# A change to a kernel

A Trainium2 kernel in raw Bass. Each change is traced through the code before it is run; then its result is given, and at the end why.

## The inputs

From the reference program:

~~~python
D_MODEL = 1024
BATCH = 1
SEQ = 256
DEPTH = 1
SB_WIDTH = D_MODEL // 2
SB_HEAD_DIM = 64
SB_HEADS = SB_WIDTH // SB_HEAD_DIM
SB_BLOCK = 128
HGRN_WIDTH = D_MODEL // 2
HGRN_HEAD_DIM = 128
HGRN_HEADS = HGRN_WIDTH // HGRN_HEAD_DIM
HGRN_CHUNK = 64
N_EXPERTS = 32
TOP_K = 4
D_FF = D_MODEL
SWIGLU_ALPHA = 1.702
SWIGLU_LIMIT = 7.0
EXPERT_BLOCK = 128
DEEPNORM_ALPHA = (2 * DEPTH) ** 0.25
DEEPNORM_BETA = (8 * DEPTH) ** -0.25
LN_EPS = 1e-5
RMS_EPS = 1e-6
IN_SPLITS = (SB_WIDTH, SB_WIDTH, SB_WIDTH, HGRN_WIDTH, HGRN_WIDTH, HGRN_WIDTH, HGRN_WIDTH, D_MODEL, D_MODEL)
IN_WIDTH = sum(IN_SPLITS)
GRID_W = 64
HEAD_DIM = 64
NA_HEADS = D_MODEL // 256
NA_WIDTH = NA_HEADS * HEAD_DIM
NA_KR_MAX = 8
NA_KC = 16
MLA_HEADS = D_MODEL // 128
MLA_NOPE = 64
MLA_ROPE = 32
MLA_V = 64
MLA_Q_RANK = 384
MLA_KV_RANK = 256
MLA_WIDTH = MLA_HEADS * MLA_V
ROPE_THETA = 10000.0
Q_BLOCK = 128
CONV_WIDTH = D_MODEL // 4
CONV_K = 3
D_MIX = NA_WIDTH + MLA_WIDTH + CONV_WIDTH
EPS = 1e-6
def setup_inputs(seed=0):
    out = dict(first_inputs(seed))
    for name, value in second_inputs(seed + 1).items():
        if name != "x":
            out[name + "_2"] = value
    return out
def setup_inputs(seed=0):
    import zlib
    import numpy as np
    out = dict(_drawn_inputs(seed))
    spreads = {}
    factors = {'hgrn_lb_logits': 8.0,
     'hgrn_norm_g': 6.514,
     'router_b': 6.779,
     'expert_b_up': 8.0,
     'expert_b_down': 8.0,
     'norm1_g_2': 3.602,
     'norm2_g_2': 3.8,
     'na_q_g_2': 8.0,
     'na_k_g_2': 8.0,
     'na_rpb_2': 8.0,
     'mla_q_a_g_2': 8.0,
     'mla_kv_a_g_2': 4.115,
     'mla_qn_g_2': 8.0,
     'mla_kn_g_2': 8.0,
     'mla_qr_g_2': 8.0,
     'mla_kr_g_2': 8.0,
     'conv_b_2': 64.0,
     'out_norm_g_2': 3.978}
    for name, (base, spread) in spreads.items():
        noise = np.random.default_rng([zlib.crc32(name.encode()), seed]).standard_normal(out[name].shape)
        drawn = base * np.exp(spread * noise) if base else spread * noise
        out[name] = __import__('jax').numpy.asarray(drawn.astype(out[name].dtype))
    for name, factor in factors.items():
        out[name] = (out[name] * factor).astype(out[name].dtype)
    return out
~~~

## The kernel

This version passes the check below. Parts that the changes do not touch are left out, as marked.

~~~python
from contextlib import ExitStack
import numpy as np
import concourse.bass as bass
from concourse import mybir
F32 = mybir.dt.float32
I32 = mybir.dt.int32
U32 = mybir.dt.uint32
R32 = mybir.dt.float32r
ALU = mybir.AluOpType
ACT = mybir.ActivationFunctionType
AX = mybir.AxisListType
P = 128
T = 256
TT = T // P
D = 1024
KD = D // P
CH = 256
SLOTS = 12
EARLY = 6
RING1 = 4
# ... lines 21 to 27 left out
E = 32
# ... lines 29 to 33 left out
PER = 12
# ... lines 35 to 38 left out
NA = 4
# ... lines 40 to 45 left out
ROWS, at = {}, 0
for name, n in (("lb", 8), ("hnorm", 4), ("convw", 6), ("convb", 2), ("onorm", 8), ("n1", 8), ("n2", 8),
                ("bada", 48), ("cqg", 3), ("ckvg", 2), ("naq", 1), ("nak", 1), ("c", 8), ("q96", 1), ("k96", 1)):
    ROWS[name] = at
    at += n
NROWS = at
SHIFT1, SCALE1, GATE1, SHIFT2, SCALE2, GATE2 = range(0, 48, 8)
# ... lines 53 to 55 left out
def act_copy(nc, out, x):
    return nc.scalar.activation(out, x, ACT.Copy)
# ... lines 58 to 61 left out
    def link(ins):
        c[1] += 1
        ins.then_inc(c[0], 1)
        eng.wait_ge(c[0], c[1])
# ... lines 66 to 68 left out
    def link(ins):
        c[0] += 1
        assert c[0] <= per
        ins.then_inc(sem, 1)
        eng.wait_ge(sem, base + c[0])
# ... lines 74 to 105 left out
def first_chunks(a):
# ... lines 107 to 109 left out
    for kind, c in FIRST:
# ... lines 111 to 113 left out
        else:
            w = tiled[{"in": "w_in", "ada": "w_ada_2", "out": "w_out"}[kind]]
            c = IN_ORDER[c] if kind == "in" else c
            out.append((w[:, :, c * CH:(c + 1) * CH], 8, CH))
    return out
def last_chunks(a):
# ... lines 120 to 122 left out
    for c0, n in ((768, CH), (1024, CH), (1280, 160), (0, CH), (256, CH)):
# ... lines 124 to 127 left out
    for c0 in (512, 1440, 1440 + CH, 1440 + 2 * CH):
        out.append((into[:, :, c0:c0 + CH], 8, CH))
    w = a["w_out_2"][0].rearrange("(k p) n -> p k n", p=P)
    for c in range(4):
        out.append((w[:, :, c * CH:(c + 1) * CH], 8, CH))
    w = a["w_gu_2"][0].rearrange("(k p) n -> p k n", p=P)
    for c in range(F2 // CH):
        for half in (0, F2):
            out.append((w[:, :, half + c * CH:half + (c + 1) * CH], 8, CH))
    w = a["w_down_2"][0].rearrange("(j k p) n -> j p k n", p=P, k=2)
    for c in range(KF2 // 2):
        out.append((w[c], 2, 1024))
    return out
COLUMN = {0: 768, 1: 1024, 2: 1280, 3: 0, 4: 256, 8: 512}
BANK = {0: 0, 1: 1, 2: 2, 3: 3, 4: 0, 8: 1, 9: 2, 10: 3, 11: 7}
EVAC_BEFORE = {4: 1, 8: 2, 9: 3, 10: 4}
CONV_AT = 8
L_UQ = 5
L_UKV = 7
L_V = 8
L_CONV = 9
L_OUT = 12
L_GU = 16
L_DOWN = 38
N_LAST = 49
def slot_first(k, i, kt, n):
    kind, c = FIRST[i]
    return k.ring[:, OUT_SLOT + c if kind == "out" else i % RING1, 0:kt * n].rearrange("p (k n) -> p k n", k=kt)
def slot_last(k, i, kt, n):
    return k.ring[:, LATE[i % len(LATE)], 0:kt * n].rearrange("p (k n) -> p k n", k=kt)
def load_first(k, sp, lo, hi):
    for i in range(lo, min(hi, N_FIRST)):
        src, kt, n = k.first[i]
        if i >= RING1:
            kind, c = FIRST[i - RING1]
            if kind == "ada":
                sp.wait_ge(k.ada_step, c // 2 + 1)
            elif kind == "in":
                sp.wait_ge(k.w_low1, 2 * c + 2)
        kind = FIRST[i][0]
        sp.dma_start(slot_first(k, i, kt, n), src).then_inc(k.out_in if kind == "out" else k.first_in[i % RING1], 16)
def first_arrived(k, eng, kind, c):
# ... lines 170 to 172 left out
    else:
        eng.wait_ge(k.first_in[i % RING1], 16 * (i // RING1 + 1))
    _, kt, n = k.first[i]
    return slot_first(k, i, kt, n)
def high_half(nc, k, act, n):
    kind, c, half = SPLITS[n]
    w = first_arrived(k, act, kind, c).rearrange("p k n -> p (k n)")
    if n >= 4:
        act.wait_ge(k.half_used, n - 3)
    act_copy(nc, k.whi1[:, n % 4, :], w[:, half * 1024:(half + 1) * 1024]).then_inc(k.w_high1, 1)
def low_half(nc, k, dve, n):
    kind, c, half = SPLITS[n]
    i = FIRST.index((kind, c))
    _, kt, cols = k.first[i]
    w = slot_first(k, i, kt, cols).rearrange("p k n -> p (k n)")
    dve.wait_ge(k.w_high1, n + 1)
    nc.vector.tensor_tensor(k.wlo1[:, n % 4, :], w[:, half * 1024:(half + 1) * 1024],
                            k.whi1[:, n % 4, :].bitcast(F32), ALU.subtract).then_inc(k.w_low1, 1)
# ... lines 191 to 193 left out
PASSES = ((0, 0), (0, 1), (1, 0))
# ... lines 195 to 201 left out
        last = nc.tensor.matmul(k.ps[g:g + 32, 7, :].rearrange("p (s n) -> p s n", s=2),
                                k.cwin[:, q, 31 - pair:63 - pair], w[:, :, q, :], start=(pair == 0 and q < 4),
                                stop=(pair == N_ADA - 1 and q >= 4), skip_group_check=True)
# ... lines 205 to 208 left out
        last = nc.tensor.matmul(k.ps[:, 6, m * 32:(m + 1) * 32], k.ada_acc[:, m * P:(m + 1) * P], k.pick[:, :],
                                start=True, stop=True)
# ... lines 211 to 233 left out
def transpose_tokens(nc, k, out, x, first, n, wait=None):
    for t in range(TT):
        if wait is not None:
            wait(t)
        for j in range(n):
            last = nc.tensor.transpose(out[:, j * T + t * P:j * T + (t + 1) * P],
                                       x[:, t, (first + j) * P:(first + j + 1) * P], k.ident[:, :])
    return last
# ... lines 242 to 248 left out
def first_mix(nc, k, a):
    sem = k.sem
# ... lines 251 to 255 left out
    o_done, o_copied, on_ready, turned = (sem(n) for n in ("hg_out", "hg_copied", "hg_normed", "hg_turned"))
# ... lines 257 to 269 left out
    with k.ctx_block("first_mix") as blk:
        @blk.sync
        def _(sp):
            for half in range(2):
# ... lines 274 to 280 stand in the diff
            sp.dma_start(k.b_up[:, :], a["expert_b_up"][0]).then_inc(k.bias_in, 16)
            load_first(k, sp, RING1, FIRST.index(("branch", 0)) + RING1)
            for dst, src in k.broadcasts:
                sp.dma_start(dst, src).then_inc(k.bcast_in, 16)
        @blk.gpsimd
        def _(pool):
            link = chain(k, pool, "pool")
            link(nc.gpsimd.memset(k.ident[:, :], 0.0))
            nc.gpsimd.affine_select(out=k.ident[:, :], in_=k.ident[:, :], compare_op=ALU.not_equal, fill=1.0,
# ... lines 290 to 302 left out
            for l, n in enumerate(LEVELS):
# ... lines 304 to 314 left out
        def _(pe):
# ... lines 316 to 332 left out
            def z(g):
# ... lines 334 to 337 left out
                for b in range(2):
# ... lines 339 to 341 left out
                    last = nc.tensor.matmul(k.ps[:, bank, T:T + P], key[:, P:T], q[:, P:T], start=False, stop=False,
                                            skip_group_check=True)
                last.then_inc(z_done, 1)
            def keep_sums(g):
                pe.wait_ge(lk_ready, g + 1)
                for b in range(2):
                    bank, lk = pair[g % 2][b], k.lk[g % 2]
                    nc.tensor.matmul(k.ps[:, bank, 0:T], k.tri[:, :], lk[:, b, 0:T], start=False, stop=False,
                                     skip_group_check=True)
                    nc.tensor.matmul(k.ps[:, bank, P:T], k.ones[:, :], lk[:, b, T:T + P], start=False, stop=False,
                                     skip_group_check=True)
                    last = nc.tensor.matmul(k.ps[:, bank, T:T + P], k.tri[:, :], lk[:, b, T:T + P], start=False, stop=True,
                                            skip_group_check=True)
# ... lines 355 to 377 left out
            def chunk_half(i, half):
# ... lines 379 to 382 left out
                xs = (k.xhi, k.xlo)
# ... lines 384 to 403 left out
            for i in range(N_IN):
                for half in range(2):
# ... lines 406 to 434 left out
                    if at == (20, 1):
                        pe.wait_ge(on_ready, 1)
                        pe.wait_ge(o_evac, 3)
                        transpose_tokens(nc, k, k.flat[:, 1536:2560], k.on, 0, HEADS).then_inc(turned, 1)
# ... lines 439 to 441 left out
        def _(act):
            def evacuate(i):
# ... lines 444 to 449 left out
                elif c in (6, 7):
                    act_copy(nc, k.hq[:, j:j + 2, :], two)
# ... lines 452 to 454 left out
                elif c in (2, 3):
                    ins = act_copy(nc, k.sbk[:, j:j + 2, :], two)
                elif c in (4, 5):
                    ins = act_copy(nc, k.sbv[:, :, (c - 4) * CH:(c - 3) * CH], two)
                elif c in (10, 11):
                    ins = act_copy(nc, k.hgv[:, :, (c - 10) * CH:(c - 9) * CH], two)
                elif c in (12, 13):
                    ins = act_copy(nc, k.hgs[:, j:j + 2, :], two)
                else:
                    g = k.gates[:, 2 * (c - 14):2 * (c - 14) + 2, :]
                    ins = nc.scalar.activation(g, two, ACT.Sigmoid) if i >= 18 else act_copy(nc, g, two)
# ... lines 466 to 469 left out
            def logs(g):
# ... lines 471 to 473 left out
                link(nc.scalar.activation(el, el, ACT.Exp, scale=-1.0))
                nc.scalar.activation(el, el, ACT.Ln, bias=1.0).then_inc(l_ready, 1)
            def exps(g):
                act.wait_ge(arg_ready, g + 1)
                nc.scalar.activation(k.wt[g % 2], k.wt[g % 2], ACT.Exp).then_inc(e_ready, 1)
            def squares(t):
                act.wait_ge(o_done, t + 1)
# ... lines 481 to 493 stand in the diff
                    nc.scalar.activation(k.sgq[:, :, :], k.fbuf[:, :, :], ACT.Ln).then_inc(lb_lf_ready, 1)
                if i in (6, 7, 10, 11):
                    decays({6: 0, 7: 1, 10: 2, 11: 3}[i])
# ... lines 497 to 500 left out
            for i in range(N_IN):
                if i + 1 < N_IN:
                    high_half(nc, k, act, 2 * i + 2)
                    high_half(nc, k, act, 2 * i + 3)
                if i:
                    later(i - 1)
                if i == 1:
                    act.wait_ge(cols_ready, 2)
                    nc.scalar.activation(k.cact[:, :], k.cols[:, ROWS["c"]:ROWS["c"] + KD], ACT.Sigmoid)
                    nc.scalar.activation(lb, k.lb[:, 8:12], ACT.Sigmoid).then_inc(lb_lf_ready, 1)
                if i == 7:
                    act.wait_ge(rows_turned, 2)
                    act_copy(nc, k.bupT[:, :], hg)
# ... lines 514 to 517 left out
                if i == 18:
                    act.wait_ge(sums, 1)
                    nc.scalar.activation(root, ss, ACT.Sqrt, bias=k.eps[:, 1:2], scale=1.0 / P).then_inc(roots, 1)
# ... lines 521 to 523 left out
                if i == N_IN - 1:
                    act.wait_ge(k.ada_step, N_ADA)
                    act_copy(nc, k.ada_acc[:, :], k.ps[:, 7, :]).then_inc(k.ada_copied, 1)
# ... lines 527 to 529 left out
        def _(dve):
# ... lines 531 to 548 left out
            def weights(step):
# ... lines 550 to 557 left out
                link(nc.vector.tensor_tensor(s, k.ident[:, :], hg[:, 448:449].to_broadcast([P, P]), ALU.mult))
                for l, n in enumerate(LEVELS):
# ... lines 560 to 578 left out
            def out(g):
                dve.wait_ge(pv_done, g + 1)
                for b in range(2):
                    r = slice(64 * b, 64 * b + 64)
                    ins = nc.vector.tensor_copy(k.osbT[r, g, :], k.ps[r, pair[g % 2][b], 0:T])
                ins.then_inc(o_evac, 1)
            nc.vector.memset(k.bb[:, :, 0:1], 0.0)
# ... lines 586 to 599 stand in the diff
                if i + 1 < N_IN:
                    low_half(nc, k, dve, 2 * i + 2)
                    low_half(nc, k, dve, 2 * i + 3)
                if i == 1:
                    dve.wait_ge(consts, 2)
                    dve.wait_ge(rows_turned, 1)
                    nc.vector.tensor_copy(k.cols[:, :], k.ps[:, 7, 0:NROWS]).then_inc(cols_ready, 1)
                    dve.wait_ge(cols_ready, 1)
                    nc.vector.tensor_tensor(k.lb[:, 8:12], k.cols[:, 0:4], k.cols[:, 4:8], ALU.subtract).then_inc(cols_ready, 1)
                    nc.vector.tensor_reduce(k.pick[:, :], k.ident[:, :].rearrange("p (g e) -> p e g", e=E), AX.X, ALU.add)
                if i == 2:
                    dve.wait_ge(lb_lf_ready, 1)
                    nc.vector.tensor_tensor(k.cact[:, :], k.cact[:, :], k.cols[:, ROWS["c"]:ROWS["c"] + KD], ALU.mult)
# ... lines 613 to 676 left out
            dve.wait_ge(turned, 1)
# ... lines 678 to 702 left out
def branches(nc, k, a):
    sem = k.sem
# ... lines 705 to 709 left out
    gates, m, hT, xs = k.gates, k.xT, k.hT1, (k.xhi, k.xlo)
    ms = [[v[:, 4:8, :], v[:, 0:4, :]] for v in xs]
    lg, m8, ix, ixf, one_hot, ex = k.lg, k.m8, k.ix, k.ixf, k.one_hot, k.ex
    bank = ((4, 5), (2, 3))
    with k.ctx_block("branches") as blk:
# ... lines 715 to 732 left out
        def _(pe):
# ... lines 734 to 754 left out
            for c in range(2):
                w = first_arrived(k, pe, "branch", c)
                feature_major(nc, k.flat[:, c * 1024:(c + 1) * 1024], w, k.osbT, 4, 4).then_inc(k.first_used, 1)
# ... lines 758 to 806 left out
        def _(act):
# ... lines 808 to 816 left out
            act_copy(nc, xs[0][:, 0:4, :], k.hgT).then_inc(k.x_high, 1)
            for n in range(S_BRANCH, S_OUT):
                high_half(nc, k, act, n)
            for n, row in enumerate((GATE1, GATE2)):
                for m in range(KD):
                    ins = nc.scalar.activation(k.diag[n][:, m * P:(m + 1) * P], k.ident[:, :], ACT.Copy,
                                               scale=k.mod[:, row + m:row + m + 1])
            ins.then_inc(gd, 1)
            high_half(nc, k, act, S_OUT)
            for half in range(2):
                act.wait_ge(merged, half + 1)
                act_copy(nc, ms[0][half], k.xT[:, 4 * half:4 * half + 4, :]).then_inc(k.x_high, 1)
                for n in ((1, 2), (3, 4, 5, 6, 7))[half]:
                    high_half(nc, k, act, S_OUT + n)
            for t in range(TT):
                act.wait_ge(var, t + 1)
                nc.scalar.activation(k.root[:, t:t + 1], k.mv[:, t, 1:2], ACT.Sqrt, bias=k.eps[:, 0:1]).then_inc(root, 1)
# ... lines 834 to 836 left out
            for t in range(TT):
                act.wait_ge(negmax, t + 1)
                nc.scalar.activation(ex[:, t, :], lg[:, t, :], ACT.Exp, bias=k.small[:, t:t + 1]).then_inc(expd, 1)
# ... lines 840 to 873 left out
        def _(dve):
            link = chain(k, dve, "dve")
            def rest(n, lo, x, hi):
                dve.wait_ge(k.x_high, n)
                nc.vector.tensor_tensor(lo, x, hi.bitcast(F32), ALU.subtract).then_inc(k.x_low, 1)
# ... lines 879 to 977 left out
def experts(nc, k, a):
    sem = k.sem
# ... lines 980 to 984 left out
    gT_done, gT_ready, base_done = sem("gate_turned"), sem("gateT_ready"), sem("bias_sum_done")
# ... lines 986 to 988 left out
    up, down, turned, rows, seT = k.ps[:, 0:2, :], k.ps[:, 2, :], k.ps[:, 3:5, :], k.ps[:, 5:7, :], k.ps[:, 7, 0:T]
# ... lines 990 to 992 left out
    def flat(ap):
        return ap.rearrange("p a n -> p (a n)")
    with k.ctx_block("experts") as blk:
        @blk.sync
        def _(sp):
# ... lines 998 to 1001 left out
            def refill(first, done, lo, hi):
                for i in range(lo, hi):
                    sp.wait_ge(used, done + 2 * (i - PLACES + 1))
                    load_expert(k, sp, a, first, i)
            def rounds(done):
                with sp.Fori(0, E // 4 - 1) as g:
                    refill(g * 4, g * (2 * GROUP) + done, PLACES, GROUP + PLACES)
                refill(E - 4, done + (E - 4) * PER, PLACES, GROUP)
            rounds(0)
            with sp.If(extra > 0):
                with sp.Fori(0, extra) as r:
                    refill(0, r * (E * PER) + E * PER, 0, PLACES)
                    rounds(r * (E * PER) + E * PER)
            for dst, src in k.late_loads:
                sp.dma_start(dst, src).then_inc(k.ln_in, 16)
            done = extra * (E * PER)
            for i, slot in enumerate(LATE):
                src, kt, cols = k.last[i]
                q = (slot - EARLY) % SLOTS
                sp.wait_ge(used, done + (E * PER + q + 1 - 2 * PLACES))
                sp.dma_start(slot_last(k, i, kt, cols), src).then_inc(k.last_in[i], 16)
        @blk.tensor
        def _(pe):
            def scatter():
                for t, out in enumerate(scat):
                    for half in range(2):
# ... lines 1028 to 1038 stand in the diff
                for half in range(2):
                    last = nc.tensor.matmul(out[:, half, :], k.gateT[0:E, t * P:(t + 1) * P],
                                            k.b_dn[:, half * 512:(half + 1) * 512], start=True, stop=True)
# ... lines 1042 to 1044 left out
            def pair(group, two, n):
                pe.wait_ge(xg_ready, n + 1)
                for h in range(2):
# ... lines 1048 to 1050 left out
                    for q in range(KD):
# ... lines 1052 to 1054 left out
                        for u in range(2):
                            for a2 in range(2):
                                c = a2 * 1024 + u * 512
                                last = nc.tensor.matmul(up[a2 * CAP:(a2 + 1) * CAP, u, :], k.xg[:, q, h * CAP:(h + 1) * CAP],
                                                        w[:, c:c + 512], start=(q == 0), stop=(q == KD - 1),
                                                        skip_group_check=True)
# ... lines 1061 to 1063 left out
                    for par in range(2):
                        for j in range(4):
                            last = nc.tensor.transpose(turned[:, par, j * P:(j + 1) * P],
                                                       k.hrow[:, hidden_columns(j, par)], k.ident[:, :])
# ... lines 1068 to 1082 left out
                    for j in range(4):
# ... lines 1084 to 1086 left out
                        for kk in range(2):
                            m = 2 * j + kk
                            for a2 in range(2):
                                c = kk * D + a2 * 512
                                last = nc.tensor.matmul(down[a2 * CAP:(a2 + 1) * CAP, :], k.act[:, m % 4, m // 4, :],
                                                        w[:, c:c + 512], start=(m == 0), stop=(m == KF - 1),
                                                        skip_group_check=True)
# ... lines 1094 to 1101 left out
        def _(act):
            act.wait_ge(gT_done, 1)
            act_copy(nc, k.gateT[0:E, :], k.ps[0:E, 7, 0:T]).then_inc(gT_ready, 1)
            act.wait_ge(g_done, 1)
            act_copy(nc, k.xg[:, :, :].rearrange("p k n -> p (k n)"), flat(rows)).then_inc(xg_ready, 1)
            extra = extra_rounds(act)
            nc.scalar.activation(k.trig[:, :, :], k.ang[:, :, :], ACT.Sin).then_inc(k.trig_ready, 1)
            with act.Fori(0, extra + 1) as r, act.Fori(0, pairs) as p:
                n = r * pairs + p
                for h in range(2):
                    act.wait_ge(used, n * 24 + h * 12 + 8)
                    act_copy(nc, k.hrow[:, :], flat(up)).then_inc(hrow_ready, 1)
# ... lines 1114 to 1116 left out
                    if h == 1:
                        act.wait_ge(selps_done, n + 1)
                        act_copy(nc, k.selT[:, :], seT).then_inc(selT_ready, 1)
                        act.wait_ge(g_done, n + 2)
                        act_copy(nc, k.xg[:, :, :].rearrange("p k n -> p (k n)"), flat(rows)).then_inc(xg_ready, 1)
# ... lines 1122 to 1127 left out
        def _(dve):
            def collect(t):
                nc.vector.tensor_tensor(k.acc[:, t, :], k.acc[:, t, :], flat(scat[t]), ALU.add).then_inc(acc_done, 1)
# ... lines 1131 to 1172 left out
def second_mix(nc, k, a):
    sem = k.sem
    x_ready, rms_ready, xn_ready = (sem(n) for n in ("x2_ready", "x2_rms", "xn_ready"))
# ... lines 1176 to 1185 left out
    x2, xn, hT, acc = k.h, k.xn, k.hT2, k.acc
# ... lines 1187 to 1191 left out
    with k.ctx_block("second_mix") as blk:
# ... lines 1193 to 1196 left out
        def _(pe):
# ... lines 1198 to 1216 left out
            for t in range(TT):
                pe.wait_ge(xn_ready, t + 1)
# ... lines 1219 to 1227 left out
            transpose_tokens(nc, k, k.flat[:, 2048:3328], proj[:, :, 768:1408], 0, 5).then_inc(ck_t, 1)
# ... lines 1229 to 1248 left out
            transpose_tokens(nc, k, k.flat[:, 2048:3072], proj[:, :, 0:512], 0, 4).then_inc(na_t, 1)
# ... lines 1250 to 1317 left out
        def _(act):
# ... lines 1319 to 1325 left out
            for b in range(2):
                act.wait_ge(bm_done, 2 * b + 2)
                act_copy(nc, bm[:, b * 1024:(b + 1) * 1024], k.flat[:, b * 1024:(b + 1) * 1024]).then_inc(bm_out, 1)
            for t in range(TT):
                act.wait_ge(x_ready, t + 1)
                link(nc.scalar.activation(xn[:, t, :], x2[:, t, :], ACT.Square, accum_out=k.small[:, 2 + t:3 + t]))
                nc.scalar.activation(k.small[:, 4 + t:5 + t], k.small[:, 2 + t:3 + t], ACT.Sqrt, bias=k.eps[:, 1:2],
                                     scale=1.0 / D).then_inc(rms_ready, 1)
            def square_roots(n, parts):
                act.wait_ge(sums, n + 1)
                for lo, hi, width in parts:
                    ins = nc.scalar.activation(k.sroot[:, lo:hi], ss[:, lo:hi], ACT.Sqrt, bias=k.eps[:, 1:2],
                                               scale=1.0 / width)
                ins.then_inc(roots, 1)
            for t in range(TT):
                act.wait_ge(xnT_done, t + 5)
                for m in range(4, KD):
                    at = 2048 + t * D + m * P
                    ins = nc.scalar.activation(hT[:, m, t * P:(t + 1) * P], k.flat[:, at:at + P], ACT.Identity,
                                               bias=k.mod[:, SHIFT1 + m:SHIFT1 + m + 1], scale=k.ada[:, m:m + 1])
# ... lines 1346 to 1368 left out
            for t in range(TT):
                act_copy(nc, kv[:, t, :], k.flat[:, 2048 + t * D:2048 + (t + 1) * D]).then_inc(q_evac, 1)
            square_roots(3, ((0, 16, 64), (16, 32, 32), (32, 48, 64)))
            def exps(i):
# ... lines 1373 to 1375 left out
                for t in range(TT):
                    src = k.sB[:, i % 2, t, :] if i < NA else k.ps[:, i % 3, t * T:(t + 1) * T]
                    ins = nc.scalar.activation(k.e[:, i % 2, t, :], src, ACT.Exp, bias=k.nmax[:, i, t:t + 1],
                                               scale=1.0 if i < NA else mscale, accum_out=k.den[:, i, t:t + 1])
# ... lines 1380 to 1389 left out
            nc.scalar.activation(k.k96T[0:96, :, :].rearrange("p h t -> p (h t)"), k.flat[0:96, 2048:4096], ACT.Copy,
                                 scale=k.cols[0:96, ROWS["k96"]:ROWS["k96"] + 1]).then_inc(kT_ready, 1)
# ... lines 1392 to 1394 left out
            nc.scalar.activation(k.q96T[0:96, :, :].rearrange("p h t -> p (h t)"), k.flat[0:96, 2048:4096], ACT.Copy,
                                 scale=k.cols[0:96, ROWS["q96"]:ROWS["q96"] + 1]).then_inc(qT_ready, 1)
# ... lines 1397 to 1441 left out
        def _(dve):
# ... lines 1443 to 1458 left out
            for t in range(TT):
                dve.wait_ge(rms_ready, t + 1)
                link(nc.vector.reciprocal(k.small[:, t:t + 1], k.small[:, 4 + t:5 + t]))
                nc.vector.tensor_scalar(xn[:, t, :], x2[:, t, :], k.small[:, t:t + 1], None, ALU.mult).then_inc(xn_ready, 1)
# ... lines 1463 to 1538 left out
            nc.vector.tensor_scalar(k.naT[:, 2:4, :], k.flat[:, 2560:3072].rearrange("p (m t) -> p m t", t=T),
                                    k.cols[:, ROWS["nak"]:ROWS["nak"] + 1], None, ALU.mult).then_inc(naT_ready, 1)
# ... lines 1541 to 1574 left out
            def out(i):
                dve.wait_ge(o_done, i + 1)
                link(nc.vector.reciprocal(k.rden[:, i, :], k.den[:, i, :]))
                nc.vector.tensor_tensor(k.mixed[:, :, i * 64:(i + 1) * 64],
# ... lines 1579 to 1594 left out
def split_matmul(nc, out, stationary, moving, start, stop):
    for n, (i, j) in enumerate(((0, 0), (0, 1), (1, 0))):
        last = nc.tensor.matmul(out, stationary[i], moving[j], start=start and n == 0, stop=stop and n == 2)
    return last
def mix_sums(nc, k, link, lo, hi):
    v, sq = (x[:, :, :].rearrange("p t (g n) -> p t g n", n=64)[:, :, lo:hi] for x in (k.mixed, k.mixsq))
    link(nc.vector.tensor_tensor(sq, v, v, ALU.mult))
    for t in range(TT):
        last = nc.vector.tensor_reduce(k.ss[:, t * 16 + lo:t * 16 + hi], sq[:, t], AX.X, ALU.add)
# ... lines 1604 to 1613 stand in the diff
    x, xn, mixed, hT = k.h, k.xn, k.mixed, k.hraw
    g = mixed[:, :, :].rearrange("p t (g n) -> p (t g) n", n=64)
    with k.ctx_block("output") as blk:
        @blk.sync
        def _(sp):
            load_last(k, sp, L_OUT + len(LATE), N_LAST)
            for half in range(2):
                for t in range(TT):
                    sp.wait_ge(y_ready, half * 2 + t + 1)
                    sp.dma_start(y[0, t * P:(t + 1) * P, half * 512:(half + 1) * 512],
                                 xn[:, t, half * 512:(half + 1) * 512]).then_inc(stored, 16)
            sp.wait_ge(stored, 64)
        @blk.tensor
        def _(pe):
            def chunk(i):
                pe.wait_ge(w_high, i - L_OUT + 1)
# ... lines 1630 to 1658 stand in the diff
                            last = nc.tensor.matmul(out[:, 0:T], w[1][:, q, s], k.hhi[:, q, :], start=False,
                                                    stop=(q == KD - 1), skip_group_check=True)
                    last.then_inc(k.last_used, 1)
            pe.wait_ge(a_ready, F2 // CH - 1)
            for c in range(KF2 // 2):
                w = chunk(L_DOWN + c)
                pe.wait_ge(m_high, c + 1)
                pe.wait_ge(m_low, c + 1)
                final = c == KF2 // 2 - 1
                groups = [(half, t, kk) for half in range(2) for t in range(TT) for kk in range(2)]
                if not final:
                    groups.sort(key=lambda x: x[2])
                for half, t, kk in groups:
                    last = split_matmul(nc, k.ps[:, 4 + 2 * half + t, :],
                                        [v[:, c % 2, kk, t * P:(t + 1) * P] for v in (k.mhi, k.mlo)],
                                        [v[:, kk, half * 512:(half + 1) * 512] for v in w],
                                        c == 0 and kk == 0, final and kk == 1)
                    if final and kk == 1:
                        last.then_inc(mlp_done, 1)
                if not final:
                    last.then_inc(k.last_used, 1)
        @blk.scalar
        def _(act):
            def high_w(i):
# ... lines 1683 to 1685 left out
                act_copy(nc, k.whi[i % 2][:, :], k.ring[:, LATE[i % len(LATE)], :]).then_inc(w_high, 1)
            def high_m(c):
                act.wait_ge(a_ready, c + 1)
# ... lines 1689 to 1711 stand in the diff
                s = slice(c * CH, (c + 1) * CH)
                for t in range(TT):
                    ins = nc.scalar.activation(xn[:, t, s], x[:, t, s], ACT.Square,
                                               accum_out=k.small[:, 8 + 2 * c + t:9 + 2 * c + t])
                if c < 3:
                    high_w(L_OUT + 2 + c)
            ins.then_inc(x3_sq, 1)
            act.wait_ge(x3_sum, 1)
# ... lines 1720 to 1731 stand in the diff
                nc.scalar.activation(k.sB[:, c % 2, :, :].rearrange("p t n -> p (t n)"), k.gsum[:, c % 2, :],
                                     ACT.Sigmoid).then_inc(sig, 1)
                high_w(L_GU + 2 * c + 3)
# ... lines 1735 to 1740 left out
        def _(dve):
            link = chain(k, dve, "dve")
            def low_w(i):
                dve.wait_ge(w_high, i - L_OUT + 1)
                nc.vector.tensor_tensor(k.wlo[i % 2][:, :], k.ring[:, LATE[i % len(LATE)], :],
                                        k.whi[i % 2][:, :].bitcast(F32), ALU.subtract).then_inc(w_low, 1)
            def low_m(c):
# ... lines 1748 to 1760 stand in the diff
            for t in range(TT):
# ... lines 1762 to 1772 stand in the diff
                s = slice(c * CH, (c + 1) * CH)
                link(nc.vector.tensor_tensor(xn[:, :, s], k.ps[:, 4 + c, :].rearrange("p (t n) -> p t n", t=TT),
                                             bc(k.gB[:, 0, s], 1, TT), ALU.mult))
                nc.vector.tensor_tensor(x[:, :, s], x[:, :, s], xn[:, :, s], ALU.add).then_inc(xs, 1)
# ... lines 1777 to 1780 left out
                .then_inc(x3_sum, 1)
            dve.wait_ge(rroot, 1)
            link(nc.vector.reciprocal(k.small[:, 0:2], k.root[:, :]))
# ... lines 1784 to 1794 stand in the diff
                                               v.rearrange("p j (v t) -> p j t v", v=2), AX.X, ALU.add)
            for c in range(F2 // CH):
                low_w(L_GU + 2 * c + 2)
                dve.wait_ge(k.last_used, L_GU + 2 * c + 1)
                added(k.gsum[:, c % 2, :], c, 0).then_inc(g_sum, 1)
# ... lines 1800 to 1810 left out
                low_w(L_DOWN + c)
                low_m(c)
            for half in range(2):
                s = slice(half * 512, (half + 1) * 512)
                for t in range(TT):
                    dve.wait_ge(mlp_done, 2 * half + t + 1)
                    link(nc.vector.tensor_tensor(xn[:, t, s], k.ps[:, 4 + 2 * half + t, :], k.gB[:, 1, s], ALU.mult))
                    nc.vector.tensor_tensor(xn[:, t, s], xn[:, t, s], x[:, t, s], ALU.add).then_inc(y_ready, 1)
def program(nc, a, y):
    with ExitStack() as whole:
        k = Kit()
        k.sem = lambda name: whole.enter_context(nc.semaphore(name))
        k.ctx_block = lambda name: nc.Block(name=name)
        def sb(name, shape, dt=F32):
            return whole.enter_context(nc.sbuf_tensor(name, shape, dt))
        k.ps = whole.enter_context(nc.psum_tensor("ps", [P, 8, 512], F32))
        k.flat = k.ps[:, :, :].rearrange("p b n -> p (b n)")
        k.ring = sb("ring", [P, SLOTS, SLOT])
        k.ident, k.ones, k.strict, k.tri = (sb(n, [P, P]) for n in ("ident", "ones", "strict", "tri"))
# ... lines 1830 to 1832 left out
        k.cols = sb("cols", [P, NROWS])
        k.bupT = sb("bupT", [P, 2 * KF * E])
        k.mod, k.cact = sb("mod", [P, 48]), sb("cact", [P, KD])
        k.small = sb("small", [P, 64])
        k.h = sb("h", [P, TT, D])
        k.x, k.xT = sb("x_gates", [P, TT, D]), sb("xT_bias", [P, KD, T])
        k.gB = k.x
        k.xn = sb("xn", [P, TT, D])
        k.krg, k.qrg = sb("krg", [P, 32]), sb("qrg", [P, 32])
        k.ada, k.flip = sb("ada", [P, 2 * KD]), sb("flip", [P, P])
# ... lines 1843 to 1847 left out
        k.chosen, k.gate = (sb(n, [P, TT, E]) for n in ("chosen", "gate"))
        k.place = sb("place", [P, TT, E + 2])
# ... lines 1850 to 1852 left out
        k.first_in = [k.sem(f"first_in{i}") for i in range(RING1)]
# ... lines 1854 to 1865 left out
        k.evac, k.ln_var, k.ln_root, k.turned, k.hT_ready, k.sums, k.roots = (k.sem(n) for n in (
# ... lines 1867 to 1869 left out
        k.first, k.last = first_chunks(a), last_chunks(a)
# ... lines 1871 to 2005 left out
~~~

## The check

Each version is built for the chip and then run in the instruction-level simulator with its race detector on. The run must end, and the outputs must be finite and agree with the reference within bounds. A version can fail by a data race, a semaphore race, a deadlock, NaN or inf, wrong values, a read of memory that it has not written, or a refusal by the build. The simulator fills memory that was never written with NaN and refuses most reads of bytes that still belong to an earlier tile. The race detector takes semaphore waits and drains, with what follows from them, as order. Queue order serves between TensorE's matmuls and transposes, except in the row-tile case below; on another engine it does not order a compute instruction's write after an earlier compute instruction's read, whatever the distance. It also counts as data races, when nothing orders them, two engines on one PSUM bank and 32-partition quadrant, reads included; two matmuls from different row tiles of one tiling mode into one bank and quadrant; and two Pool instructions in which different Q7 cores both read or both write the same 16 partitions, the cores being counted from each operand's start partition. A wait on an engine's compute instruction covers its earlier compute instructions. Most reads of SBUF or PSUM bytes last written under another tensor's name are refused, padding included.

## Change 1, to the kernel above

~~~diff
--- before.py
+++ after.py
@@ -274,7 +274,7 @@
                 s = slice(half * 512, (half + 1) * 512)
                 for t in range(TT):
                     sp.dma_start(k.x[:, t, s], a["x"][0, t * P:(t + 1) * P, s]).then_inc((k.x_in, x_in2)[half], 16)
-            load_first(k, sp, 0, RING1)
+                load_first(k, sp, half, 1 if half == 0 else RING1)
             sp.wait_ge(consts, 2)
             for dst, src in k.row_loads:
                 sp.dma_start(dst, src).then_inc(rows_in, 16)
@@ -481,13 +481,12 @@
                 nc.scalar.activation(k.sq1[:, t, :], hg, ACT.Square)
                 act_copy(nc, k.on[:, t, :], hg).then_inc(o_copied, 1)
             link = chain(k, act, "act")
-            high_half(nc, k, act, 0)
             for half in range(2):
                 act.wait_ge(xT_done, half + 1)
                 s = slice(4 * half, 4 * half + 4)
                 act_copy(nc, k.xhi[:, s, :].rearrange("p k t -> p (k t)"), k.flat[:, half * 1024:(half + 1) * 1024])\
                     .then_inc(x_high, 1)
-            high_half(nc, k, act, 1)
+                high_half(nc, k, act, half)
             def later(i):
                 if i == 4:
                     act.wait_ge(f_ready, 1)
@@ -586,14 +585,13 @@
             nc.vector.memset(k.cwin[:, :, :], 0.0)
             nc.vector.memset(k.eps[:, 0:1], LN_EPS)
             link(nc.vector.memset(k.eps[:, 1:2], RMS_EPS))
-            low_half(nc, k, dve, 0)
             for half in range(2):
                 dve.wait_ge(x_high, half + 1)
                 s = slice(4 * half, 4 * half + 4)
                 nc.vector.tensor_tensor(k.xlo[:, s, :].rearrange("p k t -> p (k t)"), k.flat[:, half * 1024:(half + 1) * 1024],
                                         k.xhi[:, s, :].rearrange("p k t -> p (k t)").bitcast(F32), ALU.subtract)\
                     .then_inc(x_low, 1)
-            low_half(nc, k, dve, 1)
+                low_half(nc, k, dve, half)
             for i in range(N_IN):
                 for step in WEIGHTS_FIRST.get(i, ()):
                     weights(step)
@@ -1028,11 +1026,11 @@
                         last = nc.tensor.matmul(out[:, half, :], k.selT[:, t * P:(t + 1) * P],
                                                 k.y[:, half * 512:(half + 1) * 512], start=True, stop=True)
                     last.then_inc(sc_done, 1)
+            for t in range(TT):
+                last = nc.tensor.transpose(k.ps[0:E, 7, t * P:(t + 1) * P], k.gate[:, t, :], k.ident[:, :])
+            last.then_inc(gT_done, 1)
             pe.wait_ge(hot_ready, 1)
             gather(nc, k).then_inc(g_done, 1)
-            for t in range(TT):
-                last = nc.tensor.transpose(k.ps[0:E, 7, t * P:(t + 1) * P], k.gate[:, t, :], k.ident[:, :])
-            last.then_inc(gT_done, 1)
             pe.wait_ge(gT_ready, 1)
             pe.wait_ge(k.bias_in, 32)
             for t, out in enumerate((up, turned)):
@@ -1604,10 +1602,10 @@
     return last
 def output(nc, k, a, y):
     sem = k.sem
-    mn, mt, mT_ready, xs = (sem(n) for n in ("mix_normed", "mix_turned", "mixT_ready", "x3_added"))
+    mn, mt, xs = (sem(n) for n in ("mix_normed", "mix_turned", "x3_added"))
     rroot, xn_ready, xt = sem("x3_rms"), sem("x3_normed"), sem("x3_turned")
-    w_high, w_low, h_own, h_high, h_low, m_high, m_low = (sem(n) for n in (
-        "w_high", "w_low", "h_own", "h_high", "h_low", "mlp_high", "mlp_low"))
+    w_high, w_low, h_high, h_low, m_high, m_low = (sem(n) for n in (
+        "w_high", "w_low", "h_high", "h_low", "mlp_high", "mlp_low"))
     x3_sq, x3_sum, mlp_done = sem("x3_squares"), sem("x3_sum"), sem("mlp_done")
     g_sum = sem("gate_sum")
     sig, a_ready, stored, y_ready = sem("gate_sigmoid"), sem("mlp_ready"), sem("stored"), sem("y_out")
@@ -1630,29 +1628,38 @@
                 pe.wait_ge(w_low, i - L_OUT + 1)
                 _, kt, n = k.last[i]
                 return [v[:, 0:kt * n].rearrange("p (k n) -> p k n", k=kt) for v in (k.whi[i % 2], k.wlo[i % 2])]
-            transpose_tokens(nc, k, k.flat[:, 0:2048], mixed, 0, KD, lambda t: pe.wait_ge(mn, t + 1)).then_inc(mt, 1)
-            pe.wait_ge(h_high, 2)
-            pe.wait_ge(h_low, 2)
+            def turned(x, ready, done):
+                for t in range(TT):
+                    pe.wait_ge(ready, t + 1)
+                    for m in range(KD):
+                        ins = nc.tensor.transpose(k.flat[:, m * T + t * P:m * T + (t + 1) * P], x[:, t, m * P:(m + 1) * P],
+                                                  k.ident[:, :])
+                        if t == TT - 1:
+                            ins.then_inc(done, 1)
+            turned(mixed, mn, mt)
             for c in range(4):
                 w = chunk(L_OUT + c)
-                for t in range(TT):
-                    for q in range(KD):
-                        last = split_matmul(nc, k.ps[:, 4 + c, t * CH:(t + 1) * CH],
-                                            [v[:, q, t * P:(t + 1) * P] for v in (k.hhi, k.hlo)], [v[:, q, :] for v in w],
-                                            q == 0, q == KD - 1)
+                for q in range(KD):
+                    if c == 0:
+                        pe.wait_ge(h_low, q + 1)
+                    for t in range(TT):
+                        for u, v in PASSES:
+                            last = nc.tensor.matmul(k.ps[:, 4 + c, t * CH:(t + 1) * CH],
+                                                    (k.hhi, k.hlo)[u][:, q, t * P:(t + 1) * P], w[v][:, q, :],
+                                                    start=(q == t == u == v == 0), stop=(q == KD - 1 and t == 1 and u == 1),
+                                                    skip_group_check=True)
                 last.then_inc(k.last_used, 1)
-            transpose_tokens(nc, k, k.flat[:, 0:2048], xn, 0, KD, lambda t: pe.wait_ge(xn_ready, t + 1))\
-                .then_inc(xt, 1)
-            pe.wait_ge(h_high, 4)
-            pe.wait_ge(h_low, 4)
+            turned(xn, xn_ready, xt)
             for c in range(F2 // CH):
                 for half in range(2):
                     w = chunk(L_GU + 2 * c + half)
                     if half == 0 and c >= 2:
                         pe.wait_ge(a_ready, c - 1)
-                    for j in range(2):
-                        out = k.ps[:, 4 * (c % 2) + 2 * half + j, :]
-                        for q in range(KD):
+                    for q in range(KD):
+                        if c == half == 0:
+                            pe.wait_ge(h_low, KD + q + 1)
+                        for j in range(2):
+                            out = k.ps[:, 4 * (c % 2) + 2 * half + j, :]
                             s = slice(j * P, (j + 1) * P)
                             nc.tensor.matmul(out, w[0][:, q, s], k.hh[:, q, :, :].rearrange("p v t -> p (v t)"),
                                              start=(q == 0), stop=False, skip_group_check=True)
@@ -1689,23 +1696,16 @@
                 if c >= 2:
                     act.wait_ge(k.last_used, L_DOWN + c - 1)
                 act_copy(nc, k.mhi[:, c % 2], k.mlp[:, 2 * c:2 * c + 2, :]).then_inc(m_high, 1)
-            def high_h(n):
-                for half in range(2):
-                    s = slice(4 * half, 4 * half + 4)
-                    act.wait_ge(mT_ready if half else h_own, n + 1)
-                    act_copy(nc, k.hhi[:, s, :], hT[:, s, :]).then_inc(h_high, 1)
             link = chain(k, act, "act")
             link(nc.scalar.activation(k.root[:, :], k.eps[:, :], ACT.Sqrt))
             act.wait_ge(k.sums, 5)
             nc.scalar.activation(k.sroot[:, 0:32], k.ss[:, 0:32], ACT.Sqrt, bias=k.eps[:, 1:2], scale=1.0 / 64)\
                 .then_inc(k.roots, 1)
             high_w(L_OUT)
-            act.wait_ge(mt, 1)
-            for m in range(4, KD):
-                ins = nc.scalar.activation(hT[:, m, :], k.flat[:, m * T:(m + 1) * T], ACT.Copy,
-                                           scale=k.cols[:, ROWS["onorm"] + m:ROWS["onorm"] + m + 1])
-            ins.then_inc(mT_ready, 1)
-            high_h(0)
+            for m in range(KD):
+                act.wait_ge(mt, m + 1)
+                nc.scalar.activation(k.hhi[:, m, :], k.flat[:, m * T:(m + 1) * T], ACT.Copy,
+                                     scale=k.cols[:, ROWS["onorm"] + m:ROWS["onorm"] + m + 1]).then_inc(h_high, 1)
             high_w(L_OUT + 1)
             for c in range(4):
                 act.wait_ge(xs, c + 1)
@@ -1720,12 +1720,11 @@
             nc.scalar.activation(k.root[:, :], k.small[:, 2:4], ACT.Sqrt, bias=k.eps[:, 1:2], scale=1.0 / D)\
                 .then_inc(rroot, 1)
             high_w(L_GU + 1)
-            act.wait_ge(xt, 1)
-            for m in range(4, KD):
-                ins = nc.scalar.activation(hT[:, m, :], k.flat[:, m * T:(m + 1) * T], ACT.Identity,
-                                           bias=k.mod[:, SHIFT2 + m:SHIFT2 + m + 1], scale=k.ada[:, KD + m:KD + m + 1])
-            ins.then_inc(mT_ready, 1)
-            high_h(1)
+            for m in range(KD):
+                act.wait_ge(xt, m + 1)
+                nc.scalar.activation(k.hhi[:, m, :], k.flat[:, m * T:(m + 1) * T], ACT.Identity,
+                                     bias=k.mod[:, SHIFT2 + m:SHIFT2 + m + 1], scale=k.ada[:, KD + m:KD + m + 1])\
+                    .then_inc(h_high, 1)
             for c in range(F2 // CH):
                 high_w(L_GU + 2 * c + 2)
                 act.wait_ge(g_sum, c + 1)
@@ -1748,13 +1747,6 @@
                 dve.wait_ge(m_high, c + 1)
                 nc.vector.tensor_tensor(k.mlo[:, c % 2], k.mlp[:, 2 * c:2 * c + 2, :], k.mhi[:, c % 2].bitcast(F32),
                                         ALU.subtract).then_inc(m_low, 1)
-            def low_h(n, own):
-                own.then_inc(h_own, 1)
-                for half in range(2):
-                    s = slice(4 * half, 4 * half + 4)
-                    dve.wait_ge(h_high, 2 * n + half + 1)
-                    nc.vector.tensor_tensor(k.hlo[:, s, :], hT[:, s, :], k.hhi[:, s, :].bitcast(F32), ALU.subtract)\
-                        .then_inc(h_low, 1)
             mix_sums(nc, k, link, 8, 12).then_inc(k.sums, 1)
             dve.wait_ge(k.roots, 5)
             link(nc.vector.reciprocal(k.srs[:, 0:32], k.sroot[:, 0:32]))
@@ -1762,11 +1754,12 @@
                 v = g[:, t * 16:(t + 1) * 16, :]
                 nc.vector.tensor_tensor(v, v, bc(k.srs[:, t * 16:(t + 1) * 16], 2, 64), ALU.mult).then_inc(mn, 1)
             low_w(L_OUT)
-            dve.wait_ge(mt, 1)
-            for m in range(4):
-                ins = nc.vector.tensor_scalar(hT[:, m, :], k.flat[:, m * T:(m + 1) * T],
-                                              k.cols[:, ROWS["onorm"] + m:ROWS["onorm"] + m + 1], None, ALU.mult)
-            low_h(0, ins)
+            for m in range(KD):
+                dve.wait_ge(h_high, m + 1)
+                nc.vector.scalar_tensor_tensor(out=k.hlo[:, m, :], in0=k.flat[:, m * T:(m + 1) * T],
+                                               scalar=k.cols[:, ROWS["onorm"] + m:ROWS["onorm"] + m + 1],
+                                               in1=k.hhi[:, m, :].bitcast(F32), op0=ALU.mult, op1=ALU.subtract)\
+                    .then_inc(h_low, 1)
             low_w(L_OUT + 1)
             for c in range(4):
                 dve.wait_ge(k.last_used, L_OUT + c + 1)
@@ -1784,11 +1777,13 @@
             for t in range(TT):
                 nc.vector.tensor_scalar(xn[:, t, :], x[:, t, :], k.small[:, t:t + 1], None, ALU.mult).then_inc(xn_ready, 1)
             low_w(L_GU + 1)
-            dve.wait_ge(xt, 1)
-            for m in range(4):
-                ins = nc.vector.tensor_scalar(hT[:, m, :], k.flat[:, m * T:(m + 1) * T], k.ada[:, KD + m:KD + m + 1],
-                                              k.mod[:, SHIFT2 + m:SHIFT2 + m + 1], ALU.mult, ALU.add)
-            low_h(1, ins)
+            for m in range(KD):
+                dve.wait_ge(xt, m + 1)
+                link(nc.vector.tensor_scalar(hT[:, m, :], k.flat[:, m * T:(m + 1) * T], k.ada[:, KD + m:KD + m + 1],
+                                             k.mod[:, SHIFT2 + m:SHIFT2 + m + 1], ALU.mult, ALU.add))
+                dve.wait_ge(h_high, KD + m + 1)
+                nc.vector.tensor_tensor(k.hlo[:, m, :], hT[:, m, :], k.hhi[:, m, :].bitcast(F32), ALU.subtract)\
+                    .then_inc(h_low, 1)
             def added(out, c, half):
                 v = k.ps[:, 4 * (c % 2) + 2 * half:4 * (c % 2) + 2 * half + 2, :]
                 return nc.vector.tensor_reduce(out.rearrange("p (j t) -> p j t", j=2),
~~~

### Trace

1. Hunks in order.
   - first_mix sync: `load_first` is split, chunk 0 after the first half of x and chunks 1 to 3 after the second.
   - first_mix scalar: `high_half(0)` and `high_half(1)` move into the half loop (whi1 slots 0 and 1, `w_high1`).
   - first_mix vector: `low_half` likewise (wlo1, `w_low1`).
   - experts tensor: the gate transposes into bank 7 (`gT_done`) move ahead of `hot_ready` and `gather` (`g_done`).
   - output semaphores: `mT_ready` and `h_own` are removed.
   - output tensor: `turned` increments once per feature tile m, into flat 0:2048 (banks 0 to 3). The projection loops become q outer, t inner, with `h_low` waits per q. The first gate/up chunk also becomes q outer.
   - output scalar: hhi is written straight from PSUM, per m, for both uses.
   - output vector: `high_h` and `low_h` are gone. hlo comes from a `scalar_tensor_tensor` (first use), or from hT and a subtract (second use).

2. Loads. half=0 gives `load_first(k, sp, 0, 1)` and half=1 gives `load_first(k, sp, 1, 4)`. Chunks 0 to 3 are each issued once, and `i >= RING1` is never true. Each goes to its own `first_in[i % RING1]`, and `first_arrived` waits for 16. The later call starts at RING1=4, so nothing is doubled.

3. Could the split halves deadlock ACT and DVE? ACT: `xT_done` 1, x_high 1, w_high1 1; `xT_done` 2, x_high 2, w_high1 2. DVE: x_high 1, xlo half 0, then `low_half(0)` waits w_high1 >= 1; then x_high 2, and `low_half(1)` waits 2. ACT waits for nothing of DVE's here, since n < 4 skips `half_used`. PE's waits inside `chunk_half` are left out. ACT's copy of half 1 reads banks 2 and 3 while DVE may read banks 0 and 1: different banks. No cycle shows.

4. Experts. The transposes write bank 7 rows 0:32 and read k.gate and ident. Who writes k.gate last is in left-out lines, as is the content of `gather`; the printed `rows` is banks 5 and 6, so ACT's gateT copy from bank 7 beside it touches another bank. ACT waits `gT_done` and then `g_done`, which now matches PE's order. PE still waits `gT_ready` before the bias matmuls. Whether `hot_ready` used to cover a write of gate inside this block cannot be seen, so nothing is claimed.

5. Output, first transposes. For t=0, all eight m are written without an increment. For t=1, m=0 writes flat 128:256 and increments mt to 1; m=1 then writes flat 384:512 and gives mt 2; m=7 writes flat 1920:2048 and gives mt 8. A bank is 512 fp32 columns, so m=0 and m=1 share bank 0, 2 and 3 share bank 1, 4 and 5 share bank 2, 6 and 7 share bank 3.

6. Can ACT read a bank that PE is still writing? ACT runs `act.wait_ge(mt, m + 1)` and reads `k.flat[:, m * T:(m + 1) * T]`. With m=0 it needs mt >= 1 and reads bank 0, columns 0:256, all four quadrants. PE goes straight on to m=1, t=1 in bank 0, with no wait between the two transposes. No semaphore orders ACT's read with that write. The Trainium skill's page "PSUM — Partial Sum Buffer" says that two engines in one bank and quadrant at once collide even at disjoint columns. The old single `mt` increment came after all sixteen transposes and prevented this. The same happens at m=2, 4 and 6.

7. Does some earlier line delay ACT past the transposes? ACT has `high_w(L_OUT)` before its first wait on mt. That copy may take longer than a transpose, but it waits for nothing that follows the transposes in any printed line, and length is no order. Between two engines the detector takes only waits and drains as order, so the pair stays unordered.

8. ACT against DVE. After h_high 1, DVE's `scalar_tensor_tensor` with m=0 reads flat 0:256 in bank 0. ACT, which needs only mt >= 2, reads flat 256:512 in bank 0. Nothing from DVE holds ACT back. Two readers on one bank and quadrant count as a race as well. The operands themselves are legal: one PSUM tensor input, one SBUF input, SBUF output.

9. Projection accumulation. Bank 4+c holds t=0 in columns 0:256 and t=1 in 256:512. `start=(q == t == u == v == 0)` marks only the first matmul, clearing the bank's bits; t=1 then finds its bits clear and overwrites, and later passes add. The last matmul with q=7, t=1, u=1 carries stop. For c=0, the `h_low` waits 1 to 8 cover hlo tile q and, through DVE's wait on h_high, hhi tile q. The interleaving is sound.

10. Second transposes. xt again rises per m, so the conflict of steps 6 and 8 repeats. DVE now waits xt directly and reads the same tile as ACT, with nothing ordering the two reads, so even m=0 against m=0 is a pair.

11. First gate/up chunk. With c=half=0, q=0 waits `h_low` >= 9, meaning only that m=0 is finished. PE then writes `k.ps[:, 0, :]` and `k.ps[:, 1, :]`, 512 columns each, with start=True. Those banks hold transposed xn of m=0,1 and m=2,3. ACT and DVE have yet to read m=1 to 3 in some orders, and DVE cannot have been required to finish m=1. So PE overwrites operands still needed: a race on the same bytes, and a likely source of wrong values. The old code waited h_high 4 and h_low 4, after all reads.

12. Removed waits. `h_own` and `mT_ready` ordered hT writes across engines. In the new second use, DVE writes hT itself, linked before its subtract, and ACT no longer reads hT. hhi and hlo are rewritten only after xt, which follows PE's projection matmuls in PE order. These close; the per-bank ordering does not.

13. Weighing. The first fault met is bank 0 in output: PE's transpose for m=1 unordered against ACT's read of m=0, present on every schedule as a missing order. ACT against DVE follows, then the overwrite of step 11, whose wrong values would come after the race reports. No printed line before output shows a failure. The forecast is a data race by PSUM bank conflict.

Verdict before the run: it fails with a data race (chance of passing: 3 in 100).

### Result

The version failed with a data race.

~~~text
PsumBankConflict: PSUM bank conflict (core 0): Activation READ(ps) and the earlier PE WRITE(ps) both use PSUM bank 0, partitions 0-31, and nothing orders them: the earlier instruction is PE instruction #4232 and engine Activation is only synchronized with PE instructions through #4231.
Prior Instruction I-5507 :  PE Matmult out=[dt.float32@ps_set+384:[[4096, 128], [1, 128]]] in=[dt.float32@ident_set:[[128, 128], [1, 128]], dt.float32@xn_set+1152:[[2048, 128], [1, 128]]] start_tensor_calc=True stop_tensor_calc=True is_transpose=True tile_size=(128, 128) tile_position=(0, 0)  update:S[mix_turned]++1
Current Instruction I-6823 : ACT Activation wait:S[mix_turned]>=1 out=[dt.float32r@h_halves_set:[[4096, 128], [1, 256]]] in=[dt.float32@ps_set:[[4096, 128], [1, 256]], 0, dt.float32@cols_set+20:[[109, 128], [1, 1]], 0] func=ActivationFunctionType.Copy  update:S[h_high]++1
~~~

## Trying a fix

Step 6 found it: `mix_turned` at 1 frees ACT's read of bank 0 after PE #4231, while #4232, the m=1 transpose at offset 384, stays unordered. Waits must cover both tiles of a bank; the pairs of steps 8 and 10 and step 11's overwrite need the same.

~~~diff
--- before.py
+++ after.py
@@ -1658,5 +1658,5 @@
                     for q in range(KD):
                         if c == half == 0:
-                            pe.wait_ge(h_low, KD + q + 1)
+                            pe.wait_ge(h_low, KD + max(q + 1, 4))
                         for j in range(2):
                             out = k.ps[:, 4 * (c % 2) + 2 * half + j, :]
@@ -1704,5 +1704,5 @@
             high_w(L_OUT)
             for m in range(KD):
-                act.wait_ge(mt, m + 1)
+                act.wait_ge(mt, m // 2 * 2 + 2)
                 nc.scalar.activation(k.hhi[:, m, :], k.flat[:, m * T:(m + 1) * T], ACT.Copy,
                                      scale=k.cols[:, ROWS["onorm"] + m:ROWS["onorm"] + m + 1]).then_inc(h_high, 1)
@@ -1722,5 +1722,5 @@
             high_w(L_GU + 1)
             for m in range(KD):
-                act.wait_ge(xt, m + 1)
+                act.wait_ge(xt, m // 2 * 2 + 2)
                 nc.scalar.activation(k.hhi[:, m, :], k.flat[:, m * T:(m + 1) * T], ACT.Identity,
                                      bias=k.mod[:, SHIFT2 + m:SHIFT2 + m + 1], scale=k.ada[:, KD + m:KD + m + 1])\
@@ -1756,5 +1756,5 @@
             low_w(L_OUT)
             for m in range(KD):
-                dve.wait_ge(h_high, m + 1)
+                dve.wait_ge(h_high, m // 2 * 2 + 2)
                 nc.vector.scalar_tensor_tensor(out=k.hlo[:, m, :], in0=k.flat[:, m * T:(m + 1) * T],
                                                scalar=k.cols[:, ROWS["onorm"] + m:ROWS["onorm"] + m + 1],
@@ -1779,8 +1779,7 @@
             low_w(L_GU + 1)
             for m in range(KD):
-                dve.wait_ge(xt, m + 1)
+                dve.wait_ge(h_high, KD + m // 2 * 2 + 2)
                 link(nc.vector.tensor_scalar(hT[:, m, :], k.flat[:, m * T:(m + 1) * T], k.ada[:, KD + m:KD + m + 1],
                                              k.mod[:, SHIFT2 + m:SHIFT2 + m + 1], ALU.mult, ALU.add))
-                dve.wait_ge(h_high, KD + m + 1)
                 nc.vector.tensor_tensor(k.hlo[:, m, :], hT[:, m, :], k.hhi[:, m, :].bitcast(F32), ALU.subtract)\
                     .then_inc(h_low, 1)
~~~

Each bank now passes from PE to ACT to DVE in pairs of tiles. `h_low` at 12 proves every read of banks 0 and 1 finished before gate/up writes them; 16 covers banks 2 and 3 before the second half. The waits reach 8 on `mt` and `xt` and 16 on `h_high`, all counts that are supplied, and no cycle appears. The remaining risk is a fault in left-out lines or in the numbers, which the early stop would have hidden. Chance of passing: 88 in 100.

The patched version passed the check.

The pass confirms that the new waits supply the missing order, though not on a chip. The patch cures the fault and keeps the move to direct reads of PSUM. It gives up release per tile between PE, ACT and DVE: ACT may read a bank once both its tiles are written, DVE once ACT has read both, and the first gate/up chunk starts after four tiles of `hlo`. No run tested the `xt` or `h_low` edits alone; the hunks in first_mix and experts ran only together with the rest.

## Why change 1 failed

By the Trainium skill's page "PSUM — Partial Sum Buffer" two engines may not be in one bank and quadrant at once, reads included. Before the change one increment followed all sixteen transposes; ACT then read banks 2 and 3, and DVE banks 0 and 1. On a chip, overlapping accesses would raise `PSUM_COLLISION` and mostly give the reader wrong data.

The trace in hindsight. The verdict before the run was right. Steps 5 and 6 decided it. Step 1's list is inexact in two places: `high_h` stood in the scalar block, not the vector one, and it names only the first gate/up chunk, though the loops of every such chunk became q outer. Step 12 is wrong about `mT_ready`: ACT both raised it and waited for it, so it ordered ACT's own writes of `hT` before ACT's copy, and only `h_own` went from one engine to another. Steps 3, 4 and 7 rested partly on left-out lines.

The failing run settles only the PE and ACT pair. The ACT and DVE pairs of steps 8 and 10 and the overwrite of step 11 were not reported; they follow from the code. The patched version orders them as well: DVE waits on `h_high` for both tiles of a bank, and the first gate/up chunk waits for `h_low` at `KD + 4` before it writes banks 0 and 1.

To carry over. When one semaphore increment after a batch of PSUM writes is split into one per tile, compute which tiles share a 2 KiB bank and a 32-partition quadrant, and check that every two accesses there by different engines are ordered, reads included, and not only those to the tile's own columns. Check too that later matmuls released per tile do not write banks whose other tiles are still unread.
